# A change to a kernel

A Trainium2 kernel in raw Bass. Each change is traced through the code before it is run; then its result is given, and at the end why.

## The inputs

From the reference program:

~~~python
D_MODEL = 1024
BATCH = 1
SEQ = 256
DEPTH = 2
N_HEADS = 16
HEAD_DIM = D_MODEL // N_HEADS
ROPE_DIM = HEAD_DIM // 4
ROPE_THETA = 500000.0
NSA_KV_HEADS = 4
NSA_GROUP = N_HEADS // NSA_KV_HEADS
CMP_BLOCK = 32
CMP_STRIDE = 16
CMP_HIDDEN = 256
SEL_BLOCK = 64
SEL_TOPK = 16
WINDOW = 512
NSA_Q_CHUNK = 128
NSA_Q_DIM = N_HEADS * HEAD_DIM
NSA_KV_DIM = NSA_KV_HEADS * HEAD_DIM
NSA_IN = NSA_Q_DIM + 6 * NSA_KV_DIM + 3 * N_HEADS
MOBA_BLOCK = 256
MOBA_TOPK = 3
MOBA_Q_CHUNK = 64
D_FF = -(-8 * D_MODEL // (3 * 256)) * 256
ALPHA = (2 * DEPTH) ** 0.25
BETA = (8 * DEPTH) ** -0.25
N_NSA = (DEPTH + 1) // 2
N_MOBA = DEPTH // 2
LN_EPS = 1e-5
LARGE = 1e30
kernel_name = 'hybrid_nsa_moba_deepnorm'
~~~

The reference program's inputs, by name, type and shape:

~~~text
x: float32 [1, 256, 1024]
positions: int32 [1, 256]
nsa_w_in: float32 [1, 1024, 2608]
nsa_w_o: float32 [1, 1024, 1024]
nsa_ck_pos: float32 [1, 32, 64]
nsa_ck_w1: float32 [1, 2048, 256]
nsa_ck_w2: float32 [1, 256, 64]
nsa_cv_pos: float32 [1, 32, 64]
nsa_cv_w1: float32 [1, 2048, 256]
nsa_cv_w2: float32 [1, 256, 64]
moba_w_in: float32 [1, 1024, 3072]
moba_w_o: float32 [1, 1024, 1024]
ffn_wg: float32 [2, 1024, 2816]
ffn_wu: float32 [2, 1024, 2816]
ffn_wd: float32 [2, 2816, 1024]
ln1_g: float32 [2, 1024]
ln1_b: float32 [2, 1024]
ln2_g: float32 [2, 1024]
ln2_b: float32 [2, 1024]
~~~

## The kernel

This version passes the check below. Parts that the changes do not touch are left out, as marked.

~~~python
import math
from contextlib import ExitStack
import numpy as np
import concourse.bass as bass
from concourse import mybir
S = 256
D = 1024
HD = 64
NH = 16
KV = 4
HALF = 2
P = 128
KT = D // P
FF = 2816
FC = 256
NFC = FF // FC
CB = 32
CS = 16
NCMP = (S - CB) // CS + 1
HID = 256
ROPE = HD // 4
THETA = 500000.0
ALPHA = (2 * 2) ** 0.25
EPS = 1e-5
SCALE = HD ** -0.5
NEG = -1e30
UNIT = 2048
RAW = 3
SLOTS = 4
NSA_CHUNKS = 5
MOBA_CHUNKS = 6
U_NSA = 0
U_WO0 = U_NSA + 2 * NSA_CHUNKS
U_FF0 = U_WO0 + 4
U_MOBA = U_FF0 + 3 * NFC
U_WO1 = U_MOBA + 2 * MOBA_CHUNKS
U_FF1 = U_WO1 + 4
UNITS = U_FF1 + 3 * NFC
NSA_JOBS = 16
MOBA_JOBS = 8
JOBS = NSA_JOBS + MOBA_JOBS
def build(nc, x_rows, x_cols, stream, w_gates, w1, w2, cpos, positions, norms, out):
# ... lines 43 to 46 left out
    ALU = mybir.AluOpType
    ACT = mybir.ActivationFunctionType
    AX = mybir.AxisListType
    with ExitStack() as ctx:
        def sb(name, shape, dt=f32):
            return ctx.enter_context(nc.sbuf_tensor(name, shape, dt))
        def sem(name):
            return ctx.enter_context(nc.semaphore(name))
# ... lines 55 to 60 left out
        kk = sb("kk", [P, 8, S])
# ... lines 62 to 117 left out
        ps = ctx.enter_context(nc.psum_tensor("ps", [P, 8, 512], f32))
# ... lines 119 to 137 left out
        evac = sem("evac")
        roped = sem("roped")
        twice_ready = sem("twice_ready")
        turned = sem("turned")
        set_a = sem("set_a")
        set_v = sem("set_v")
# ... lines 144 to 178 left out
        h_lo_ready = sem("h_lo_ready")
        sums_done = sem("sums_done")
        var_ready = sem("var_ready")
        rstd_ready = sem("rstd_ready")
        x_ready = sem("x_ready")
        xT_done = sem("xT_done")
        v_step = sem("v_step")
        g_step = sem("g_step")
        stored = sem("stored")
        block = ctx.enter_context(nc.Block())
        SMALL = 6
        A_X, A_O0, A_N0, A_N1, A_O1 = 4, 12, 16, 20, 28
        KC, VC, Q0, Q1, KS, KW, MQ0, MQ1, MK0, MK1 = range(10)
        X_QUARTERS = ((0, 0), (1, 0), (0, 1), (1, 1))
        def nsa_job(i):
            t, branch = i // 2, i % 2
            s = branch * KV + t // 2
            return t, s, (64 * s, 64 * s), branch == 0, branch == 1
        def moba_job(i):
            return i, i, (128 * i, 128 * i + 64), True, True
        NSA = dict(jobs=NSA_JOBS, job=nsa_job, j0=0, a0=A_X, u=U_WO0)
        MOBA = dict(jobs=MOBA_JOBS, job=moba_job, j0=NSA_JOBS, a0=A_N1, u=U_WO1)
        MOBA_BANKS = [0, 2, 0, 2, 6, 6]
        CHUNK_BANKS = ((3, 1), (0, 3))
        AT_ONCE = 4
        TURN_UNITS = 3 * AT_ONCE
        SUM_BANK = [(2, 3, 0, 1), (4, 5, 6, 7)] * 2
        TURN_BANK = [(4, 5, 6, 7), (0, 1, 4, 5)] * 2
        PIECES = (((0, 1), (1, 2), (2, 4)), ((0, 2), (2, 4)))
        WARM_UP = 25
        OUT_PIECES = ((0, 0, 512), (0, 512, 1024), (1, 0, 512), (1, 512, 768), (1, 768, 1024))
        def open_piece(u, n):
            return 2 * u + n
        def last_piece(u, n):
            return n == len(PIECES[u]) - 1
        acc_flat = ps[:, :, :].rearrange("p b n -> p (b n)")
        x_cols_raw = twice[:, :, :, :, :].rearrange("p h g t d -> p h (g t d)")
        def x_quarter(of, q):
            half, part = X_QUARTERS[q]
            return of[:, half, 512 * part:512 * (part + 1)]
        a_hi_flat = a_hi[:, :, :, :].rearrange("p h k r -> p h (k r)")
        a_lo_flat = a_lo[:, :, :, :].rearrange("p h k r -> p h (k r)")
        set_ps = ps[:, 4:6, :].rearrange("p b (t r) -> p (b t) r", r=S)
        hT_ps = ps[:, 2, :].rearrange("p (h t r) -> p h t r", h=HALF, t=2)
        def s_bank(b, h):
            return 2 * (1 - b) + h
        def out_ps(t):
            return ps[:, 6 + t % 2, 0:S].rearrange("p (h r) -> p h r", h=HALF)
        win_ps = ps[:, 2:4, :].rearrange("p b (t r) -> p (b t) r", r=S)
        def set_target(k, lo, hi):
            if k in (Q0, Q1, MQ0, MQ1):
                i = k % 2 if k >= MQ0 else k - Q0
                return qT[lo:hi, 4 * i:4 * i + 4, :]
            i = (k - KS) if k < MQ0 else k - MK0
            return kk[lo:hi, 4 * i:4 * i + 4, :]
        @block.sync
        def _(sp):
            def load_x(q):
                sp.dma_start(x_quarter(x_cols_raw, q), x_quarter(x_cols, q)).then_inc(xT_in[q], 16)
            def load_piece(u, n):
                k0, k1 = PIECES[u][n]
                at = slice(512 * k0, 512 * k1)
                landed = raw_in[u] if last_piece(u, n) else piece_in[open_piece(u, n)]
                sp.dma_start(raw[:, u, at], stream[u, :, at]).then_inc(landed, 16)
            load_x(0)
            load_x(1)
            load_piece(0, 2)
            load_x(2)
            load_piece(1, 0)
            load_x(3)
            load_piece(1, 1)
            sp.dma_start(raw[:, 2, :], stream[2]).then_inc(raw_in[2], 16)
            sp.dma_start(pos_i[:, :], positions).then_inc(small_in, 16)
            sp.dma_start(wg_raw[:, :, :], w_gates).then_inc(small_in, 16)
            sp.dma_start(cpos_sb[:, :, :], cpos).then_inc(small_in, 16)
            sp.dma_start(w2k_sb[:, :, 0, :], w2[:, 0, :, :]).then_inc(small_in, 16)
            sp.dma_start(w2k_sb[:, :, 1, :], w2[:, 0, :, :]).then_inc(small_in, 16)
            sp.dma_start(w2v_sb[:, :, :], w2[:, 1, :, :]).then_inc(small_in, 16)
            with sp.Fori(1, UNITS // RAW) as t:
                for s in range(RAW):
                    sp.wait_ge(lo_ready, (t - 1) * RAW + s + 1)
                    unit = stream[bass.ds(t * RAW + s, 1), :, :].rearrange("a p n -> (a p) n")
                    sp.dma_start(raw[:, s, :], unit).then_inc(raw_in[s], 16)
            for n, (half, lo, hi) in enumerate(OUT_PIECES):
                sp.wait_ge(x_ready, 12 + n + 1)
                sp.dma_start(out[half, :, lo:hi], x[:, half, lo:hi]).then_inc(stored, 16)
            sp.wait_ge(stored, 16 * len(OUT_PIECES))
        @block.gpsimd
        def _(gp):
            steps = [0]
            def link(ins):
                steps[0] += 1
                ins.then_inc(g_step, 1)
                gp.wait_ge(g_step, steps[0])
            nc.gpsimd.memset(minus_half[:, :], -0.5).then_inc(warm, 1)
            freqs = np.power(np.float32(THETA), -np.arange(0, ROPE, 2, dtype=np.float32) / np.float32(ROPE))
            for j in range(ROPE // 2):
                nc.gpsimd.memset(inv[:, j:j + 1], float(freqs[j]))
                nc.gpsimd.memset(inv[:, 8 + j:9 + j], float(freqs[j]))
            nc.gpsimd.memset(phase[:, :, 0:8], 0.0)
            nc.gpsimd.memset(phase[:, 0, 8:16], 0.25)
            nc.gpsimd.memset(phase[:, 1, 8:16], math.pi / 2)
            nc.gpsimd.memset(row_ok[:, :], 1.0)
            nc.gpsimd.memset(own_head[:, :], 1.0)
            nc.gpsimd.memset(causal[:, :, :], 0.0)
            nc.gpsimd.memset(cmp_mask[:, :, :], 0.0)
            nc.gpsimd.memset(hidT[:, :, :, :, :], 0.0)
            nc.gpsimd.memset(kcz[:, :, :, :], 0.0)
            nc.gpsimd.memset(hid_rows[:, :], 0.0)
            nc.gpsimd.memset(ident_b[:, :], 0.0)
            link(nc.gpsimd.memset(ident[:, :], 0.0))
            for m in (ident, ident_b):
                nc.gpsimd.affine_select(out=m[:, :], in_=m[:, :], compare_op=ALU.not_equal, fill=1.0, base=0,
                                        pattern=[[-1, P]], channel_multiplier=1)
            nc.gpsimd.affine_select(out=causal[:, :, :], in_=causal[:, :, :], compare_op=ALU.is_ge, fill=NEG,
                                    base=0, pattern=[[0, 2], [-1, P]], channel_multiplier=1)
            nc.gpsimd.affine_select(out=cmp_mask[:, :, :], in_=cmp_mask[:, :, :], compare_op=ALU.is_ge, fill=NEG,
                                    base=1 - CB, pattern=[[P, HALF], [-CS, 16]], channel_multiplier=1)
            nc.gpsimd.affine_select(out=row_ok[:, :], in_=row_ok[:, :], compare_op=ALU.is_ge, fill=0.0,
                                    base=1 - CB, pattern=[[P, HALF]], channel_multiplier=1)
            link(nc.gpsimd.affine_select(out=own_head[:, :], in_=own_head[:, :], compare_op=ALU.is_ge, fill=0.0,
                                         base=0, pattern=[[-16, 8]], channel_multiplier=1))
            nc.gpsimd.affine_select(out=own_head[:, :], in_=own_head[:, :], compare_op=ALU.is_ge, fill=0.0,
                                    base=15, pattern=[[16, 8]], channel_multiplier=-1).then_inc(consts, 1)
            def load_gain(l):
                gp.dma_start(gain[:, 0, :], norms[l, 0:1, :].to_broadcast([P, D])).then_inc(gain_in, 16)
                gp.dma_start(gain[:, 1, :], norms[l, 1:2, :].to_broadcast([P, D])).then_inc(gain_in, 16)
            def roots(l):
                for half in range(HALF):
                    gp.wait_ge(var_ready, 2 * l + half + 1)
                    nc.gpsimd.tensor_tensor(rstd[:, l, half:half + 1], var_eps[:, l, half:half + 1],
                                            minus_half[:, :], ALU.pow).then_inc(rstd_ready, 1)
            def rows_done(sets, doubled):
                gp.wait_ge(turned, sets)
                gp.wait_ge(twice_ready, doubled)
            rows_done(Q1 + 1, 2)
            load_gain(0)
            roots(0)
            gp.wait_ge(x_ready, 4)
            load_gain(1)
            roots(1)
            rows_done(MK1 + 1, 2)
            load_gain(2)
            roots(2)
            gp.wait_ge(x_ready, 12)
            load_gain(3)
            roots(3)
        @block.scalar
        def _(act):
            units = [0]
            def copy(dst, src, scale=1.0):
                return nc.scalar.activation(dst, src, ACT.Copy, scale=scale)
            def round_unit(u, later=0):
                act.wait_ge(raw_in[u % RAW], 16 * TURN_UNITS // RAW * later + 16 * (u // RAW + 1))
                if u >= SLOTS:
                    act.wait_ge(w_used, TURN_UNITS * later + (u - SLOTS + 1))
                copy(w_hi[:, u % SLOTS, :], raw[:, u % RAW, :]).then_inc(hi_ready, 1)
            def round_to(end):
                for u in range(units[0], end):
                    round_unit(u)
                units[0] = max(units[0], end)
            def write_twice(b, lo, hi):
                for t in range(2):
                    last = copy(twice[:, :, lo:hi, t, :],
                                rows[:, b, :, HD * lo:HD * hi].rearrange("p h (g d) -> p h g d", d=HD))
                return last
            def copy_set(k):
                act.wait_ge(turned, k + 1)
                copy(set_target(k, 0, HD), (win_ps if k == KW else set_ps)[0:HD]).then_inc(set_a, 1)
            for n in range(2):
                at = slice(512 * n, 512 * (n + 1))
                act.dma_start(raw[:, 0, at], stream[0, :, at]).then_inc(piece_in[n], 16)
            act.wait_ge(warm, 1)
            copy(cmp_stat[:, 3, 0:1], minus_half[:, :])
            def x_hi(q):
                act.wait_ge(xT_in[q], 16)
                copy(x_quarter(a_hi_flat, q), x_quarter(x_cols_raw, q)).then_inc(a_hi_ready, 1)
            def part_hi(u, n):
                k0, k1 = PIECES[u][n]
                at = slice(512 * k0, 512 * k1)
                if last_piece(u, n):
                    act.wait_ge(raw_in[u], 16)
                else:
                    act.wait_ge(piece_in[open_piece(u, n)], 16)
                copy(w_hi[:, u, at], raw[:, u, at]).then_inc(hi_ready if last_piece(u, n) else piece_hi, 1)
            x_hi(0)
            part_hi(0, 0)
# ... lines 366 to 376 left out
            def load_w1(piece):
                at = slice(CS // 2 * (piece % 2), CS // 2 * (piece % 2 + 1))
                act.dma_start(w1_sb[:, piece // 2, at], w1[:, piece // 2, at]).then_inc(w1_in, 16)
            load_w1(0)
            act.wait_ge(small_in, 16 * SMALL)
            copy(wg_hi[:, :, :], wg_raw[:, :, :]).then_inc(wg_hi_ready, 1)
            load_w1(1)
            act.wait_ge(w_used, 2)
            copy(rows[:, 0, :, :], ps[:, 0:2, :]).then_inc(evac, 1)
            round_to(5)
            load_w1(2)
            load_w1(3)
            act.wait_ge(evac, 1)
            act.wait_ge(a_lo_ready, A_X)
            write_twice(0, 4, 8)
            act.wait_ge(roped, 1)
            write_twice(0, 0, 4).then_inc(twice_ready, 1)
            act.wait_ge(w_used, 4)
            copy(rows[:, 1, :, :], ps[:, 2:4, :], SCALE).then_inc(evac, 1)
            round_to(6)
            act.wait_ge(gatesT_done, 1)
            act.wait_ge(consts, 1)
            copy(hid_rows[0:48, :], ps[0:48, 0, 0:S]).then_inc(gatesT_ready, 1)
            round_to(8)
            copy_set(Q0)
            act.wait_ge(gates_done, 1)
            nc.scalar.activation(gates[:, :, :, :].rearrange("p h n c -> p h (n c)"),
# ... lines 404 to 406 left out
            act.wait_ge(w_used, 6)
            copy(rows[:, 0, :, :], ps[:, 0:2, :], SCALE).then_inc(evac, 1)
            round_to(10)
            act.wait_ge(hid_done, 1)
            for kv in range(2):
                at = slice(HD * kv, HD * kv + KV * NCMP)
                last = nc.scalar.activation(hid_rows[at, :], ps[at, 6, 0:HID], ACT.Gelu_apprx_tanh)
            last.then_inc(hid_rows_ready, 1)
            copy_set(Q1)
            act.wait_ge(hidT_done, 1)
            copy(hidT[:, :, :, :, 0:NCMP].rearrange("p m k g n -> p (m k) g n"),
                 ps[:, 6, 256:512].rearrange("p (a c) -> p a c", c=64)[:, :, 0:KV * NCMP]
                 .rearrange("p a (g n) -> p a g n", n=NCMP)).then_inc(hid_ready, 1)
            round_to(11)
            act.wait_ge(w_used, 8)
            copy(rows[:, 1, :, :], ps[:, 2:4, :]).then_inc(evac, 1)
            act.wait_ge(roped, 4)
            write_twice(1, 0, 8).then_inc(twice_ready, 1)
            act.wait_ge(s_cmp_ready, 1)
            nc.scalar.activation(e_cmp[:, :, :, :], e_cmp[:, :, :, :], ACT.Exp).then_inc(e_cmp_ready, 1)
            copy_set(KS)
            copy_set(KW)
            round_to(U_WO0 + 2)
            act.wait_ge(e_cmpT_done, 1)
            copy(e_cmpT, ps[:, 1, :].rearrange("p (b h r) -> p b h r", b=2, h=HALF)).then_inc(e_cmpT_ready, 1)
            act.dma_start(x[:, :, :], x_rows).then_inc(x_in, 16)
            def attend(jobs, job, j0, a0, u, evacuate_values):
                def exp(i):
                    b = i % 2
                    act.wait_ge(max_ready, j0 + i + 1)
                    if i >= 2:
                        act.wait_ge(pT_done, j0 + i - 1)
                    for half in range(HALF):
                        keys = P * (half + 1)
# ... lines 441 to 447 left out
                def outputs_hi(i):
                    act.wait_ge(pv_done, j0 + i + 1)
                    t = job(i)[0]
                    copy(a_hi[:, :, t, :], out_ps(t)).then_inc(a_hi_ready, 1)
                exp(0)
                exp(1)
                round_to(u + 2)
                evacuate_values()
                for i in range(jobs):
# ... lines 457 to 461 left out
                    if i >= 2:
                        act.wait_ge(pv_done, j0 + i - 1)
                    copy(probsT[:, i % 2, :], acc_flat[:, 2048:2816]).then_inc(pT_ready, 1)
                    if i + 2 < jobs:
                        exp(i + 2)
# ... lines 467 to 469 left out
            def norm_hi(l, u):
                round_to(u + 2 if l % 2 == 0 else u + 3)
                for half in range(HALF):
                    for part in range(2):
                        act.wait_ge(xT_done, 4 * l + 2 * half + part + 1)
                        copy(a_hi[:, half, 4 * part:4 * part + 4, :],
                             ps[:, TURN_BANK[l][2 * half + part], :].rearrange("p (k r) -> p k r", k=4)
                             ).then_inc(a_hi_ready, 1)
                    if half == 0:
                        round_to(u + 4)
            def ffn(u0, c0):
                def silu_of(c, whole):
                    act.wait_ge(w_used, whole)
                    nc.scalar.activation(silu[:, :, :], ps[:, 0:2, 0:FC], ACT.Silu).then_inc(silu_ready, 1)
                def silu_half(half, bank):
                    return nc.scalar.activation(silu[:, half, :], ps[:, bank, 0:FC], ACT.Silu)
                def hidden_hi(c, hi=h_hi):
                    act.wait_ge(hT_done, c0 + c + 1)
                    copy(hi[:, :, :, :], hT_ps).then_inc(h_hi_ready, 1)
                act.wait_ge(first_sums, u0 // U_FF1 + 1)
                silu_half(0, CHUNK_BANKS[0][0]).then_inc(first_silu, 1)
# ... lines 491 to 515 left out
            def nsa_values():
                act.wait_ge(w_used, U_WO0)
                copy(values[:, :, 0:512], ps[:, 6:8, :]).then_inc(evac, 1)
            def moba_values(n):
                act.wait_ge(w_used, U_MOBA + 2 * (4 + n) + 2)
                copy(values[:, :, 512 * n:512 * (n + 1)], ps[:, 6:8, :]).then_inc(evac, 1)
            attend(**NSA, evacuate_values=nsa_values)
            norm_hi(0, U_FF0)
            ffn(U_FF0, 0)
            norm_hi(1, U_MOBA)
            for n in range(MOBA_CHUNKS - 1):
# ... lines 527 to 531 left out
                if n in (2, 3):
                    act.wait_ge(turned, MQ0 + n - 1)
                if n < 4:
                    copy(rows[:, b, :, :], ps[:, 2 * b:2 * b + 2, :], SCALE if n < 2 else 1.0).then_inc(evac, 1)
                else:
                    moba_values(0)
# ... lines 538 to 544 left out
        def _(dve):
            steps = [0]
            units = [0]
            def link(ins):
                steps[0] += 1
                ins.then_inc(v_step, 1)
                dve.wait_ge(v_step, steps[0])
            def step(ins):
                steps[0] += 1
                ins.then_inc(v_step, 1)
                return steps[0]
            def minus(dst, a, b):
                return nc.vector.tensor_tensor(dst, a, b, ALU.subtract)
            def rest_of_unit(u, later=0):
                dve.wait_ge(hi_ready, TURN_UNITS * later + (u + 1))
                minus(w_lo[:, u % SLOTS, :], raw[:, u % RAW, :], w_hi[:, u % SLOTS, :].bitcast(f32)).then_inc(lo_ready, 1)
            def rest_of_quarter(u, n):
                at = slice(512 * n, 512 * (n + 1))
                if n == 0:
                    dve.wait_ge(hi_ready, u + 1)
                ins = minus(w_lo[:, u % SLOTS, at], raw[:, u % RAW, at], w_hi[:, u % SLOTS, at].bitcast(f32))
                if n == 3:
                    ins.then_inc(lo_ready, 1)
                    units[0] = u + 1
            def rest_to(end):
                for u in range(units[0], end):
                    rest_of_unit(u)
                units[0] = max(units[0], end)
            def rotate(b, chunks, count, heads):
                dve.wait_ge(evac, chunks)
                r = rows[:, b, :, 0:heads * HD].rearrange("p h (n d) -> p h n d", d=HD)
                t, u = turn[:, 0, :, 0:heads, :], turn[:, 1, :, 0:heads, :]
                def wide(table, lo, hi):
                    return table[:, :, lo:hi].unsqueeze(2).to_broadcast([P, HALF, heads, hi - lo])
                nc.vector.tensor_tensor(t, r[:, :, :, 0:16], wide(cos2, 0, 16), ALU.mult)
                nc.vector.tensor_tensor(u[:, :, :, 0:8], r[:, :, :, 8:16], wide(sin2, 0, 8), ALU.mult)
                link(nc.vector.tensor_tensor(u[:, :, :, 8:16], r[:, :, :, 0:8], wide(sin2, 8, 16), ALU.mult))
                nc.vector.tensor_tensor(r[:, :, :, 0:16], t, u, ALU.add).then_inc(roped, 1)
                dve.wait_ge(roped, count)
            def copy_set(k):
                dve.wait_ge(turned, k + 1)
                nc.vector.tensor_copy(set_target(k, HD, P), (win_ps if k == KW else set_ps)[HD:P]).then_inc(set_v, 1)
            def x_lo(q):
                dve.wait_ge(a_hi_ready, q + 1)
                minus(x_quarter(a_lo_flat, q), x_quarter(x_cols_raw, q),
                      x_quarter(a_hi_flat, q).bitcast(f32)).then_inc(a_lo_ready, 1)
            def part_lo(u, n):
                k0, k1 = PIECES[u][n]
                at = slice(512 * k0, 512 * k1)
                if last_piece(u, n):
                    dve.wait_ge(hi_ready, u + 1)
                else:
                    dve.wait_ge(piece_hi, open_piece(u, n) + 1)
                minus(w_lo[:, u, at], raw[:, u, at],
                      w_hi[:, u, at].bitcast(f32)).then_inc(lo_ready if last_piece(u, n) else piece_lo, 1)
            nc.vector.memset(warm_in[:, :], 1.0).then_inc(warm_in_ready, 1)
            x_lo(0)
# ... lines 602 to 618 left out
            ROUND = 1.5 * 2.0 ** 23
# ... lines 620 to 627 left out
            LIMIT = 3.1415925
# ... lines 629 to 639 left out
            for kv, k in ((0, KC), (1, VC)):
                dve.wait_ge(turned, k + 1)
                for part in range(2):
                    lo = HD * part
                    src = ps[lo:lo + HD, 4 + 2 * kv:6 + 2 * kv, :].rearrange("p b (g n j) -> p j (b g) n", n=16, j=CS)
                    last = nc.vector.tensor_tensor(
                        blocks[lo:lo + HD, kv, :, :, :], src[:, :, :, part:part + NCMP],
                        cpos_sb[lo:lo + HD, kv, :].unsqueeze(2).unsqueeze(3).to_broadcast([HD, CS, KV, NCMP]), ALU.add)
                last.then_inc(set_v, 1)
            rest_to(6)
            rotate(1, 2, 2, 8)
            rest_to(7)
            copy_set(Q0)
            rest_to(9)
            rotate(0, 3, 3, 8)
            rest_to(10)
            copy_set(Q1)
            dve.wait_ge(hid_ready, 1)
            for m in range(2):
# ... lines 659 to 663 left out
            for part in range(2):
                lo = HD * part
                nc.vector.tensor_copy(kcz[lo:lo + HD, :, part, :],
                                      ps[lo:lo + HD, 1, 0:64].rearrange("p (g n) -> p g n", g=KV))
            for hb in range(2):
                last = nc.vector.tensor_tensor(
                    vcz[:, hb, :, :], ps[:, 1, 64 * (hb + 1):64 * (hb + 2)].unsqueeze(1).to_broadcast([P, 8, HD]),
                    own_head[:, :].unsqueeze(2).to_broadcast([P, 8, HD]), ALU.mult)
            last.then_inc(kv_cmp_ready, 1)
            rest_to(11)
            dve.wait_ge(s_cmpT_done, 1)
            nc.vector.tensor_copy(s_cmpT, ps[:, 0, :].rearrange("p (b h r) -> p b h r", b=2, h=HALF)).then_inc(s_cmpT_ready, 1)
            dve.wait_ge(s_cmp_done, 1)
            link(nc.vector.tensor_tensor(
                e_cmp[:, :, :, :], ps[:, 1, :].rearrange("p (h n c) -> p h n c", h=HALF, c=16),
                cmp_mask[:, :, :].unsqueeze(2).to_broadcast([P, HALF, NH, 16]), ALU.add))
            rotate(1, 4, 4, 8)
            link(nc.vector.tensor_reduce(cmp_stat[:, 0, :].rearrange("p (h n) -> p h n", h=HALF), e_cmp, AX.X, ALU.max))
            minus(e_cmp, e_cmp, cmp_stat[:, 0, :].rearrange("p (h n) -> p h n", h=HALF).unsqueeze(3)
                  .to_broadcast([P, HALF, NH, 16])).then_inc(s_cmp_ready, 1)
            copy_set(KS)
            copy_set(KW)
            dve.wait_ge(e_cmp_ready, 1)
            link(nc.vector.tensor_reduce(cmp_stat[:, 1, :].rearrange("p (h n) -> p h n", h=HALF), e_cmp, AX.X, ALU.add))
            link(nc.vector.reciprocal(cmp_stat[:, 2, :], cmp_stat[:, 1, :]))
            dve.wait_ge(gates_ready, 1)
            by_head = cmp_stat[:, 2:4, :].rearrange("p s (h n) -> p s h n", h=HALF)
            link(nc.vector.tensor_tensor(by_head[:, 1], by_head[:, 0], gates[:, :, :, 0], ALU.mult))
            link(nc.vector.tensor_tensor(by_head[:, 0], by_head[:, 1],
                                         row_ok[:, :].unsqueeze(2).to_broadcast([P, HALF, NH]), ALU.mult))
            nc.vector.tensor_tensor(e_cmp[:, :, :, :], e_cmp[:, :, :, :], by_head[:, 0].unsqueeze(3).to_broadcast([P, HALF, NH, 16]),
                                    ALU.mult).then_inc(e_cmp_scaled, 1)
            def attend(jobs, job, j0, a0, u):
                def row_maxima(i):
                    b = i % 2
                    dve.wait_ge(s_ready, j0 + i + 1)
                    for half in range(HALF):
                        keys = P * (half + 1)
                        last = nc.vector.tensor_reduce(
                            neg_max[:, j0 + i, half, :],
                            ps[:, s_bank(b, 0):s_bank(b, 1) + 1, P * half:P * half + keys], AX.X, ALU.max, negate=True)
                    last.then_inc(max_ready, 1)
                def scale_probs(i):
                    dve.wait_ge(p_ready, j0 + i + 1)
                    link(nc.vector.reciprocal(coef[:, j0 + i, :, :], sums[:, j0 + i, :, :]))
                    for half in range(HALF):
                        keys = P * (half + 1)
                        for h in range(2):
                            at = slice(2 * P * half + h * keys, 2 * P * half + (h + 1) * keys)
                            one_over_sum = coef[:, j0 + i, half, h:h + 1]
                            if j0 == 0:
                                gate = gates[:, half, i // 2 * 2 + h, 1 + i % 2:2 + i % 2]
                                last = nc.vector.tensor_scalar(probs[:, i % 2, at], probs[:, i % 2, at],
                                                               one_over_sum, gate, ALU.mult, ALU.mult)
                            else:
                                last = nc.vector.tensor_scalar(probs[:, i % 2, at], probs[:, i % 2, at],
                                                               one_over_sum, None, ALU.mult)
                    last.then_inc(p_scaled, 1)
                def outputs_lo(i):
                    t = job(i)[0]
                    dve.wait_ge(a_hi_ready, a0 + t + 1)
                    minus(a_lo[:, :, t, :], out_ps(t), a_hi[:, :, t, :].bitcast(f32)).then_inc(a_lo_ready, 1)
# ... lines 726 to 746 left out
                def quarter_sums(half, part):
                    if half == 1 and (part == 1 or l % 2 == 0):
                        dve.wait_ge(w_used, u - 1 + part)
                    else:
                        dve.wait_ge(sums_done, 5 * (l // 2) + 2 * (l % 2) + 2 * half + part + 1)
                def add_residual(half, part):
                    at = slice(512 * part, 512 * (part + 1))
                    quarter_sums(half, part)
                    return step(nc.vector.scalar_tensor_tensor(x[:, half, at], x[:, half, at], ALPHA,
                                                               ps[:, SUM_BANK[l][2 * half + part], :], ALU.mult, ALU.add))
                def quarter_statistics(half, part):
                    dve.wait_ge(v_step, add_residual(half, part))
                    return step(nc.vector.bn_stats(bn[:, part, :], x[:, half, 512 * part:512 * (part + 1)]))
                def last_quarter_statistics(half):
                    dve.wait_ge(v_step, quarter_statistics(half, 1))
                    aggregated = step(nc.vector.bn_aggr(mean_var[:, l, half, :], bn[:, :, :].rearrange("p a b -> p (a b)")))
                    dve.wait_ge(v_step, aggregated)
                    nc.vector.tensor_scalar(var_eps[:, l, half:half + 1], mean_var[:, l, half, 1:2],
                                            EPS, None, ALU.add).then_inc(var_ready, 1)
# ... lines 766 to 778 left out
                def columns_lo(half, part):
                    dve.wait_ge(a_hi_ready, a0 + 2 * half + part + 1)
                    minus(a_lo[:, half, 4 * part:4 * part + 4, :],
                          ps[:, TURN_BANK[l][2 * half + part], :].rearrange("p (k r) -> p k r", k=4),
                          a_hi[:, half, 4 * part:4 * part + 4, :].bitcast(f32)).then_inc(a_lo_ready, 1)
# ... lines 784 to 803 left out
                def hidden(c):
                    dve.wait_ge(silu_ready, c0 + c + 1)
                    nc.vector.tensor_tensor(h_rows[:, :, :], silu[:, :, :], ps[:, 0:2, FC:2 * FC],
                                            ALU.mult).then_inc(h_ready, 1)
                def hidden_lo(c, hi=h_hi, lo=h_lo):
                    dve.wait_ge(h_hi_ready, c0 + c + 1)
                    minus(lo[:, :, :, :], hT_ps, hi[:, :, :, :].bitcast(f32)).then_inc(h_lo_ready, 1)
                def hidden_half(half, bank):
                    return nc.vector.tensor_tensor(h_rows[:, half, :], silu[:, half, :], ps[:, bank, FC:2 * FC], ALU.mult)
# ... lines 813 to 858 left out
        def _(pe):
            def product(dst, hi, lo, m_hi, m_lo, start, stop):
                nc.tensor.matmul(dst, hi, m_hi, start=start, stop=False)
                nc.tensor.matmul(dst, hi, m_lo, start=False, stop=False)
                return nc.tensor.matmul(dst, lo, m_hi, start=False, stop=stop)
            def rows_by_weights(u, unit, half, bank, tiles=range(4)):
                s = u % SLOTS
                for k in tiles:
                    at = slice(512 * k, 512 * (k + 1))
                    kt = 4 * unit + k
                    last = product(ps[:, bank, :], a_hi[:, half, kt, :], a_lo[:, half, kt, :],
                                   w_hi[:, s, at], w_lo[:, s, at], start=kt == 0, stop=kt == KT - 1)
                return last
            def one_unit(u, unit, banks, halves=(0, 1), count=None):
                pe.wait_ge(lo_ready, (u if count is None else count) + unit + 1)
                for half in halves:
                    last = rows_by_weights(u + unit, unit, half, banks[half])
                if 1 in halves:
                    last.then_inc(w_used, 1)
            def chunk(u, banks, count=None):
                for unit in range(2):
                    one_unit(u, unit, banks, count=count)
            def turn_x(l, half):
                for part in range(2):
                    pe.wait_ge(x_ready, 4 * l + 2 * half + part + 1)
                    for k in range(4 * part, 4 * part + 4):
                        at = 512 * TURN_BANK[l][2 * half] + P * k
                        last = nc.tensor.transpose(acc_flat[:, at:at + P], x[:, half, P * k:P * (k + 1)], ident[:, :])
                    last.then_inc(xT_done, 1)
            def first_chunk(u, ready, l, banks, next_bank):
                for half in range(HALF):
# ... lines 890 to 895 left out
                    if half == 0:
# ... lines 897 to 902 left out
                        rows_by_weights(u + 2, 0, 0, next_bank, tiles=range(2, 4))
            def set_free(k):
                if k > Q0:
                    pe.wait_ge(set_a, k - 2)
                pe.wait_ge(set_v, k)
            def turn_rows(k, b):
                for t in range(4):
                    for half in range(HALF):
                        last = nc.tensor.transpose(set_ps[:, t, P * half:P * (half + 1)],
                                                   rows[:, b, half, P * t:P * (t + 1)], ident[:, :])
                last.then_inc(turned, 1)
            def turn_twice(g0, dst):
                for g in range(KV):
                    for half in range(HALF):
                        last = nc.tensor.transpose(dst[:, g, P * half:P * (half + 1)],
                                                   twice[:, half, g0 + g, :, :].rearrange("p t d -> p (t d)"), ident[:, :])
                last.then_inc(turned, 1)
            pe.wait_ge(warm_in_ready, 1)
            for _ in range(WARM_UP):
# ... lines 922 to 933 left out
            pe.wait_ge(consts, 1)
            pe.wait_ge(twice_ready, 1)
            turn_twice(0, set_ps)
            turn_twice(4, ps[:, 6:8, :].rearrange("p b (t r) -> p (b t) r", r=S))
            pe.wait_ge(wg_lo_ready, 1)
            pe.wait_ge(evac, 1)
            for k in range(KT):
                last = product(ps[0:48, 0, 0:S], wg_hi[:, k, :], wg_lo[:, k, :], a_hi[:, :, k, :], a_lo[:, :, k, :],
# ... lines 942 to 946 left out
            rows_by_weights(4, 0, 0, 0).then_inc(w_used, 1)
            pe.wait_ge(roped, 2)
            set_free(Q0)
            turn_rows(Q0, 1)
# ... lines 951 to 961 left out
            last.then_inc(hid_done, 1)
            pe.wait_ge(roped, 3)
            set_free(Q1)
            turn_rows(Q1, 0)
            pe.wait_ge(evac, 2)
            one_unit(6, 0, (2, 3), halves=(0,))
            pe.wait_ge(hid_rows_ready, 1)
# ... lines 969 to 973 left out
            pe.wait_ge(rep_ready, 1)
            pe.wait_ge(evac, 3)
            for m in range(2):
                nc.tensor.matmul(ps[:, 1, 0:64], w2k_sb[:, m, :, :].rearrange("p t d -> p (t d)"),
# ... lines 978 to 983 left out
            one_unit(6, 1, (2, 3), halves=(0,))
            pe.wait_ge(set_a, 2)
            pe.wait_ge(set_v, Q1 + 1)
            pe.wait_ge(kv_cmp_ready, 1)
            for t in range(8):
                on, at = 32 * (t % 4), S * (t // 4)
                last = nc.tensor.matmul(ps[on:on + 32, 0, at:at + S], kcz[:, t // 2, :, :].rearrange("p t n -> p (t n)"),
                                        qT[:, t, :], start=True, stop=True)
            last.then_inc(s_cmpT_done, 1)
            one_unit(6, 1, (2, 3), halves=(1,))
            pe.wait_ge(s_cmpT_ready, 1)
            for half in range(HALF):
                for b in range(2):
                    at = 256 * half + P * b
                    last = nc.tensor.transpose(ps[:, 1, at:at + P], s_cmpT[:, b, half, :], ident[:, :])
            last.then_inc(s_cmp_done, 1)
            pe.wait_ge(gates_ready, 1)
            one_unit(8, 0, (6, 7))
            pe.wait_ge(twice_ready, 2)
            turn_twice(0, set_ps)
            pe.wait_ge(evac, 4)
            turn_twice(4, win_ps)
            def scores(job, j0, i):
                q, k = job(i)[:2]
                b = i % 2
                if j0 + i >= 2:
                    pe.wait_ge(p_ready, j0 + i - 1)
                for half in range(HALF):
                    keys = P * (half + 1)
                    for h in range(2):
                        on = slice(HD * h, HD * (h + 1))
                        nc.tensor.matmul(ps[:, s_bank(b, h), P * half:P * half + keys], qT[on, q, P * half:P * (half + 1)],
                                         kk[on, k, 0:keys], start=half == 0, stop=False)
                for h in range(2):
                    diagonal = ps[:, s_bank(b, h), :].rearrange("p (c k) -> p c k", k=S)[:, :, 0:P]
                    last = nc.tensor.matmul(diagonal, ident_b[:, :], causal[:, :, :], start=False, stop=True)
                last.then_inc(s_ready, 1)
# ... lines 1021 to 1034 left out
            def weigh_values(job, j0, i, a0):
# ... lines 1036 to 1044 left out
                for h in range(2):
                    nc.tensor.matmul(dst[HD * h:HD * (h + 1)], values[:, 0, cols[h]:cols[h] + HD],
                                     probsT[:, b, S * h:S * (h + 1)], start=j0 > 0, stop=False)
                for h in range(2):
# ... lines 1049 to 1051 left out
            def attend(jobs, job, j0, a0, u):
                for i in range(jobs):
# ... lines 1054 to 1065 left out
                    if i == 1:
                        pe.wait_ge(evac, NSA_CHUNKS + (MOBA_CHUNKS if j0 > 0 else 0))
                        if j0 == 0:
                            pe.wait_ge(e_cmpT_ready, 1)
# ... lines 1070 to 1072 left out
            def output_weights(u, a0, l):
                for unit in range(2, 4):
                    pe.wait_ge(lo_ready, u + unit + 1)
                    pe.wait_ge(a_lo_ready, a0 + 7)
                    rows_by_weights(u + unit, 1, 0, SUM_BANK[l][unit - 2], tiles=range(3))
                    pe.wait_ge(a_lo_ready, a0 + 8)
                    rows_by_weights(u + unit, 1, 0, SUM_BANK[l][unit - 2], tiles=range(3, 4)).then_inc(sums_done, 1)
                for unit in range(4):
                    if unit == 2:
                        turn_x(l, 0)
                    rows_by_weights(u + unit, unit // 2, 1, SUM_BANK[l][2 + unit % 2]).then_inc(w_used, 1)
            def ffn(u0, c0, ready, l):
                def down_part(s, half, k, hi, lo, start, stop, c):
                    at = slice(1024 * k + 512 * c, 1024 * k + 512 * (c + 1))
                    return product(ps[:, 4 + 2 * half + c, :], hi[:, half, k, :], lo[:, half, k, :],
                                   w_hi[:, s, at], w_lo[:, s, at], start=start, stop=stop)
                def down(s, start):
                    for half in range(HALF):
                        for k in range(2):
                            for c in range(2):
                                last = down_part(s, half, k, h_hi, h_lo, start and k == 0, False, c)
                    last.then_inc(w_used, 1)
                def turn_hidden(c):
                    pe.wait_ge(h_ready, c0 + c + 1)
                    for half in range(HALF):
                        for t in range(2):
                            last = nc.tensor.transpose(hT_ps[:, half, t, :], h_rows[:, half, P * t:P * (t + 1)], ident[:, :])
                    last.then_inc(hT_done, 1)
                def step(c, at, later):
                    chunk(at - 1, (0, 1), count=later + (at - 1))
                    pe.wait_ge(h_lo_ready, c0 + c)
                    pe.wait_ge(lo_ready, later + (at + 2))
                    down((at + 1) % SLOTS, False)
                    turn_hidden(c)
# ... lines 1107 to 1136 left out
                    last.then_inc(sums_done, 1)
                for k in range(2):
                    for cols in range(2):
                        last = down_part(s_before, 1, k, h_hi, h_lo, False, False, cols)
                last.then_inc(w_used, 1)
                for cols in range(2):
                    if cols == 1 and l + 1 < 3:
                        turn_x(l + 1, 0)
                    for k in range(2):
                        last = down_part(s_last, 1, k, last_hi, last_lo, False, k == 1, cols)
                    last.then_inc(sums_done if cols == 0 else w_used, 1)
            one_unit(8, 1, (6, 7), halves=(0,))
            pe.wait_ge(set_a, KW - 1)
            pe.wait_ge(set_v, KW + 1)
            scores(nsa_job, 0, 0)
            pe.wait_ge(e_cmp_scaled, 1)
            for hb in range(2):
                for half in range(HALF):
                    at = P * (2 * hb + half)
                    last = nc.tensor.transpose(ps[:, 1, at:at + P],
                                               e_cmp[:, half, 8 * hb:8 * hb + 8, :].rearrange("p n c -> p (n c)"), ident[:, :])
            last.then_inc(e_cmpT_done, 1)
            rows_by_weights(9, 1, 1, 7, tiles=range(2))
            pe.wait_ge(e_cmpT_ready, 1)
            scores(nsa_job, 0, 1)
            rows_by_weights(9, 1, 1, 7, tiles=range(2, 4)).then_inc(w_used, 1)
# ... lines 1163 to 1165 left out
            for n in range(MOBA_CHUNKS - 1):
                if n == 0:
                    first_chunk(U_MOBA, A_N0, 1, (0, 1), MOBA_BANKS[1])
                elif n == 1:
                    one_unit(U_MOBA + 2, 0, (2, 3), halves=(1,))
                    one_unit(U_MOBA + 2, 1, (2, 3))
                else:
                    pe.wait_ge(evac, NSA_CHUNKS + n - 1)
                    b = MOBA_BANKS[n]
                    chunk(U_MOBA + 2 * n, (b, b + 1))
                if 1 <= n:
                    pe.wait_ge(roped, NSA_CHUNKS - 1 + n)
                    set_free(MQ0 + n - 1)
                    turn_rows(MQ0 + n - 1, (n - 1) % 2)
            scores(moba_job, NSA_JOBS, 0)
            scores(moba_job, NSA_JOBS, 1)
            pe.wait_ge(evac, NSA_CHUNKS + 5)
            chunk(U_MOBA + 2 * 5, (6, 7))
            set_free(MK1 + 1)
            attend(**MOBA)
            output_weights(U_WO1, A_N1, 2)
            ffn(U_FF1, NFC, A_O1, 2)
def _unit(block):
    return block.reshape(-1, P, block.shape[-1]).transpose(1, 0, 2).reshape(P, -1)
def _columns(w, lo, hi):
    return [_unit(w[512 * i:512 * (i + 1), lo:hi]) for i in range(2)]
def _output(w):
    cols = [_columns(w, 512 * c, 512 * (c + 1)) for c in range(2)]
    return [cols[c][tiles] for tiles in range(2) for c in range(2)]
def _network(wg, wu, wd):
    units = []
    for c in range(NFC):
        at = slice(FC * c, FC * (c + 1))
        units += _columns(np.concatenate([wg[:, at], wu[:, at]], axis=1), 0, 2 * FC)
        if c > 0:
            units.append(_unit(wd[FC * (c - 1):FC * c]))
    units.append(_unit(wd[FC * (NFC - 1):]))
    return units
def kernel(x, positions, nsa_w_in, nsa_w_o, nsa_ck_pos, nsa_ck_w1, nsa_ck_w2, nsa_cv_pos, nsa_cv_w1, nsa_cv_w2,
# ... lines 1205 to 1220 left out
    def halves(w):
        return w.reshape(2, CS, HD, -1).transpose(0, 2, 1, 3).reshape(P, CS, -1)
# ... lines 1223 to 1237 left out
    for name, value in arrays.items():
        arrays[name] = np.ascontiguousarray(value)
        ins[name] = nc.dram_tensor(name, arrays[name].shape, mybir.dt.from_np(arrays[name].dtype),
                                   kind="ExternalInput").ap()
    out = nc.dram_tensor("out", [HALF, P, D], mybir.dt.float32, kind="ExternalOutput").ap()
# ... lines 1243 to 1247 left out
~~~

## The check

Each version is built for the chip and then run in the instruction-level simulator with its race detector on. The run must end, and the outputs must be finite and agree with the reference within bounds. A version can fail by a data race, a semaphore race, a deadlock, NaN or inf, wrong values, a read of memory that it has not written, or a refusal by the build. The simulator fills memory that was never written with NaN and refuses most reads of bytes that still belong to an earlier tile.

## Change 1, to the kernel above

~~~diff
--- before.py
+++ after.py
@@ -188,7 +188,7 @@
         block = ctx.enter_context(nc.Block())
         SMALL = 6
         A_X, A_O0, A_N0, A_N1, A_O1 = 4, 12, 16, 20, 28
-        KC, VC, Q0, Q1, KS, KW, MQ0, MQ1, MK0, MK1 = range(10)
+        KC, VC, Q0, Q1, KS, MQ0, MQ1, MK0, MK1 = range(9)
         X_QUARTERS = ((0, 0), (1, 0), (0, 1), (1, 1))
         def nsa_job(i):
             t, branch = i // 2, i % 2
@@ -224,12 +224,11 @@
             return 2 * (1 - b) + h
         def out_ps(t):
             return ps[:, 6 + t % 2, 0:S].rearrange("p (h r) -> p h r", h=HALF)
-        win_ps = ps[:, 2:4, :].rearrange("p b (t r) -> p (b t) r", r=S)
         def set_target(k, lo, hi):
             if k in (Q0, Q1, MQ0, MQ1):
-                i = k % 2 if k >= MQ0 else k - Q0
+                i = k - MQ0 if k >= MQ0 else k - Q0
                 return qT[lo:hi, 4 * i:4 * i + 4, :]
-            i = (k - KS) if k < MQ0 else k - MK0
+            i = k - MK0
             return kk[lo:hi, 4 * i:4 * i + 4, :]
         @block.sync
         def _(sp):
@@ -308,16 +307,15 @@
                     gp.wait_ge(var_ready, 2 * l + half + 1)
                     nc.gpsimd.tensor_tensor(rstd[:, l, half:half + 1], var_eps[:, l, half:half + 1],
                                             minus_half[:, :], ALU.pow).then_inc(rstd_ready, 1)
-            def rows_done(sets, doubled):
+            def rows_done(sets):
                 gp.wait_ge(turned, sets)
-                gp.wait_ge(twice_ready, doubled)
-            rows_done(Q1 + 1, 2)
+            rows_done(KS + 1)
             load_gain(0)
             roots(0)
             gp.wait_ge(x_ready, 4)
             load_gain(1)
             roots(1)
-            rows_done(MK1 + 1, 2)
+            rows_done(MK1 + 1)
             load_gain(2)
             roots(2)
             gp.wait_ge(x_ready, 12)
@@ -344,7 +342,11 @@
                 return last
             def copy_set(k):
                 act.wait_ge(turned, k + 1)
-                copy(set_target(k, 0, HD), (win_ps if k == KW else set_ps)[0:HD]).then_inc(set_a, 1)
+                copy(set_target(k, 0, HD), set_ps[0:HD]).then_inc(set_a, 1)
+            def copy_keys():
+                act.wait_ge(turned, KS + 1)
+                copy(kk[0:HD, 0:8:2, :], set_ps[0:HD])
+                copy(kk[HD:P, 0:8:2, :], set_ps[0:HD]).then_inc(set_a, 1)
             for n in range(2):
                 at = slice(512 * n, 512 * (n + 1))
                 act.dma_start(raw[:, 0, at], stream[0, :, at]).then_inc(piece_in[n], 16)
@@ -420,12 +422,9 @@
             round_to(11)
             act.wait_ge(w_used, 8)
             copy(rows[:, 1, :, :], ps[:, 2:4, :]).then_inc(evac, 1)
-            act.wait_ge(roped, 4)
-            write_twice(1, 0, 8).then_inc(twice_ready, 1)
             act.wait_ge(s_cmp_ready, 1)
             nc.scalar.activation(e_cmp[:, :, :, :], e_cmp[:, :, :, :], ACT.Exp).then_inc(e_cmp_ready, 1)
-            copy_set(KS)
-            copy_set(KW)
+            copy_keys()
             round_to(U_WO0 + 2)
             act.wait_ge(e_cmpT_done, 1)
             copy(e_cmpT, ps[:, 1, :].rearrange("p (b h r) -> p b h r", b=2, h=HALF)).then_inc(e_cmpT_ready, 1)
@@ -583,7 +582,11 @@
                 dve.wait_ge(roped, count)
             def copy_set(k):
                 dve.wait_ge(turned, k + 1)
-                nc.vector.tensor_copy(set_target(k, HD, P), (win_ps if k == KW else set_ps)[HD:P]).then_inc(set_v, 1)
+                nc.vector.tensor_copy(set_target(k, HD, P), set_ps[HD:P]).then_inc(set_v, 1)
+            def copy_keys():
+                dve.wait_ge(turned, KS + 1)
+                nc.vector.tensor_copy(kk[0:HD, 1:8:2, :], set_ps[HD:P])
+                nc.vector.tensor_copy(kk[HD:P, 1:8:2, :], set_ps[HD:P]).then_inc(set_v, 1)
             def x_lo(q):
                 dve.wait_ge(a_hi_ready, q + 1)
                 minus(x_quarter(a_lo_flat, q), x_quarter(x_cols_raw, q),
@@ -681,8 +684,7 @@
             link(nc.vector.tensor_reduce(cmp_stat[:, 0, :].rearrange("p (h n) -> p h n", h=HALF), e_cmp, AX.X, ALU.max))
             minus(e_cmp, e_cmp, cmp_stat[:, 0, :].rearrange("p (h n) -> p h n", h=HALF).unsqueeze(3)
                   .to_broadcast([P, HALF, NH, 16])).then_inc(s_cmp_ready, 1)
-            copy_set(KS)
-            copy_set(KW)
+            copy_keys()
             dve.wait_ge(e_cmp_ready, 1)
             link(nc.vector.tensor_reduce(cmp_stat[:, 1, :].rearrange("p (h n) -> p h n", h=HALF), e_cmp, AX.X, ALU.add))
             link(nc.vector.reciprocal(cmp_stat[:, 2, :], cmp_stat[:, 1, :]))
@@ -999,10 +1001,9 @@
             last.then_inc(s_cmp_done, 1)
             pe.wait_ge(gates_ready, 1)
             one_unit(8, 0, (6, 7))
-            pe.wait_ge(twice_ready, 2)
-            turn_twice(0, set_ps)
-            pe.wait_ge(evac, 4)
-            turn_twice(4, win_ps)
+            pe.wait_ge(roped, 4)
+            set_free(KS)
+            turn_rows(KS, 1)
             def scores(job, j0, i):
                 q, k = job(i)[:2]
                 b = i % 2
@@ -1146,8 +1147,8 @@
                         last = down_part(s_last, 1, k, last_hi, last_lo, False, k == 1, cols)
                     last.then_inc(sums_done if cols == 0 else w_used, 1)
             one_unit(8, 1, (6, 7), halves=(0,))
-            pe.wait_ge(set_a, KW - 1)
-            pe.wait_ge(set_v, KW + 1)
+            pe.wait_ge(set_a, KS - 1)
+            pe.wait_ge(set_v, KS + 1)
             scores(nsa_job, 0, 0)
             pe.wait_ge(e_cmp_scaled, 1)
             for hb in range(2):
~~~

### Trace

1. Hunks in order.
- Set names: `KW` goes, so `MQ0..MK1` become 5..8.
- `win_ps` (banks 2-3) goes, and `set_target` gets new indices into `qT` and `kk`.
- gpsimd: `rows_done` waits on `turned` only, with `KS + 1` and then `MK1 + 1`.
- ACT: `copy_set` always reads `set_ps` (banks 4-5), and `copy_keys` is new. The `write_twice(1, 0, 8)` call goes with its wait and its `twice_ready` increment.
- DVE: the same `copy_set` change, with its own `copy_keys`.
- PE: two `turn_twice` calls and the waits `twice_ready` 2 and `evac` 4 go. `roped` 4, `set_free(KS)` and `turn_rows(KS, 1)` come in. The waits before `scores` use `KS`.

2. Which head lands where? Before, `write_twice(1, 0, 8)` put head g of `rows[:,1]` twice side by side. `turn_twice(0, ...)` fed `kk` 0..3 and `turn_twice(4, ...)` fed `kk` 4..7, so the `kk` index equals the head 0..7 on both partition halves. Now `turn_rows` transposes columns `P*t:P*(t+1)`. Tile t has head 2t on partitions 0-63 and head 2t+1 on 64-127. ACT writes `kk[0:HD, 0:8:2, :]` and `kk[HD:P, 0:8:2, :]` from `set_ps[0:HD]`: tiles 0,1,2,3 go to 0,2,4,6. DVE writes 1,3,5,7 from `set_ps[HD:P]`. All 8 indices on both halves are covered. For job 0, s = 0. For job 15, t = 7 and branch = 1, so s = 4 + 3 = 7, as before.

3. Operand legality. Source and destination are both [64, 4, 256], and the last destination index is 6 or 7, inside 8. The step of 2 is in a later dim and stays inside the partition row. Dim 0 steps one row, which is what the Trainium skill's SBUF page asks for. The output starts at partition 64 while the input starts at 0 (and the reverse on DVE). Each operand takes its own start address, and 0 and 64 are quadrant starts. The DVE copies have one PSUM input, so the two-SBUF-input hang condition does not apply.

4. Could ACT and DVE collide in banks 4-5? ACT reads partitions 0-63 and DVE reads 64-127, in different quadrants. The Trainium skill's PSUM page reports accesses to different quadrants of one bank as clean. PE's next writes there need a `set_free`. Meanwhile PE uses banks 6-7, then 2-3 and 1.

5. Counts for `turned`: KC, VC, Q0, Q1 bring it to 4, and `turn_rows(KS, 1)` to 5. Both `copy_keys` wait for `KS + 1` = 5. `set_v` has 1, 2 from KC and VC, 3, 4 from Q0 and Q1, and 5 from KS. `set_a` has 1, 2, 3. `set_free(KS)` waits for `set_a` 2 and `set_v` 4, so Q1 has left banks 4-5. Before `scores`, PE waits for `set_a` >= 3 and `set_v` >= 5. Those are exactly the two key copies.

6. Each `copy_keys` puts the increment only on its second copy. Could the first still be writing? ACT and DVE queues are strict FIFO by the skill, and its VectorE page describes the pipeline draining before the next op starts. The page warns that this drain is not a visibility fence for a dependent same-engine read. Neither of these two copies reads or writes bytes that the other writes. The reader is PE, behind a semaphore on the second copy. Four of PE's heads rest on first copies, whose writes precede the second copy's completion in the FIFO. The same arrangement carries data in `write_twice` and in the `kcz`/`vcz` block under `last.then_inc`. Some reliance on ordered completion remains, and nothing printed contradicts it.

7. Is `rows[:,1]` ready for PE? `rotate(1, 4, 4, 8)` waits `evac` 4, links its products, then increments `roped` on the final add. PE waits `roped` 4. Columns 16-63 of each head come from ACT's evacuation, ordered through `evac` 4 and then `roped` 4. That chain also replaces the removed `evac` 4 wait: `scores(nsa_job, 0, 0)` has b = 0 and writes banks 2 and 3, which ACT had read before `evac` 4.

8. Deadlock by the new wait? DVE reaches that rotate after `s_cmpT_done` and `s_cmp_done`, both issued earlier by PE. ACT's fourth evacuation waits `w_used` 8, from PE's `one_unit(6, 1, (2, 3), halves=(1,))`, also earlier. ACT then waits `s_cmp_ready`, which follows the DVE rotate. DVE's `copy_keys` needs only `turned` 5. DVE then waits `e_cmp_ready`, which ACT issues before its own `copy_keys`. There is no cycle.

9. The gpsimd side: does `gain` share bytes with `rows` or `twice`? Its allocation is left out. If it shares `rows`, the old pair of waits covered Q1's transposes and ACT's read of `rows[:,1]`. The new reader of `rows[:,1]` is PE, and `turned` 5 covers it, along with rotate and evacuation behind it. `twice` gets no new access. `MK1 + 1` = 9 equals all sets.

10. ACT's next write of `rows[:,1]` is its MoBA evacuation n = 1. ACT has already waited `turned` 5 in `copy_keys`, so the transposes have finished reading.

11. MoBA renumbering. `set_target(MQ0)` gives i = 0 and MQ1 gives 1. `k % 2` would have been wrong with MQ0 = 5, but it is replaced. MK0 and MK1 give 0 and 1. n = 1: `set_free(5)` waits `set_a` 3 and `set_v` 5, met. n = 2: ACT waits `turned` 6, reached after MQ0. n = 3: 7. n = 4: `set_free(8)` waits 6 and 8. The last, `set_free(9)`, waits `set_a` 7 and `set_v` 9, and the totals are 3 + 4 and 5 + 4. `roped` still reaches the same values.

12. MoBA key writes: ACT overwrites `kk[0:HD]` slots that DVE wrote for odd heads. PE's `set_free` took `set_v` 5 before the transpose that ACT awaits, and score reads precede on PE. The overwrite is ordered. Parts of `attend` are left out and not relied on for the verdict.

13. Weighing: no fault was followed to an end. The riskiest access is `scores` reading `kk[64:128]` even heads, now written by ACT across partitions. It is closed by `pe.wait_ge(set_a, KS - 1)` = 3, with DVE's half closed by `set_v` 5. The head mapping and all counts agree, so the forecast is that this version passes.

Verdict before the run: it passes the check (chance of passing: 90 in 100).

### Result

The version passed the check.

## Why change 1 passed

A near version failed with a data race:

~~~text
PsumBankConflict: PSUM bank conflict (core 0): Activation READ(ps) and the earlier DVE READ(ps) both use PSUM bank 4, partitions 0-31, and nothing orders them: the earlier instruction is DVE instruction #67 and engine Activation is only synchronized with DVE instructions through #66.
Prior Instruction I-1053 : DVE TensorCopy wait:S[turned]>=5 out=[dt.float32@kk_set+131072:[[2048, 64], [512, 4], [1, 256]]] in=[dt.float32@ps_set+2048:[[4096, 64], [1, 1024]]] 
Current Instruction I-283 : ACT Activation wait:S[turned]>=5 out=[dt.float32@kk_set:[[2048, 64], [512, 4], [1, 256]]] in=[dt.float32@ps_set+2048:[[4096, 64], [1, 1024]], 0, 1, 0] func=ActivationFunctionType.Copy 
~~~

From that version to this one:

~~~diff
--- before.py
+++ after.py
@@ -347,5 +347,5 @@
                 act.wait_ge(turned, KS + 1)
                 copy(kk[0:HD, 0:8:2, :], set_ps[0:HD])
-                copy(kk[0:HD, 1:8:2, :], set_ps[HD:P]).then_inc(set_a, 1)
+                copy(kk[HD:P, 0:8:2, :], set_ps[0:HD]).then_inc(set_a, 1)
             for n in range(2):
                 at = slice(512 * n, 512 * (n + 1))
@@ -586,5 +586,5 @@
             def copy_keys():
                 dve.wait_ge(turned, KS + 1)
-                nc.vector.tensor_copy(kk[HD:P, 0:8:2, :], set_ps[0:HD])
+                nc.vector.tensor_copy(kk[0:HD, 1:8:2, :], set_ps[HD:P])
                 nc.vector.tensor_copy(kk[HD:P, 1:8:2, :], set_ps[HD:P]).then_inc(set_v, 1)
             def x_lo(q):
~~~

The easiest place to break is the new pair of `copy_keys`. Both engines leave on `turned` 5, nothing orders them with each other, and both read `set_ps`, banks 4-5. What keeps them apart is the source partitions. Both ACT copies read `set_ps[0:HD]`, the second through `copy(kk[HD:P, 0:8:2, :], set_ps[0:HD])`. Both DVE copies read `set_ps[HD:P]`, the first through `nc.vector.tensor_copy(kk[0:HD, 1:8:2, :], set_ps[HD:P])`. The lane change is made on the `kk` side instead, and the four destinations do not overlap.

The near version split the work by destination half. Its first DVE copy, `kk[HD:P, 0:8:2, :]` from `set_ps[0:HD]`, is I-1053: output offset 131072 is partition 64 and the input starts at partition 0. ACT's `copy(kk[0:HD, 0:8:2, :], set_ps[0:HD])` is I-283, with the same input. The message reports bank 4, partitions 0-31, with ACT synchronized only through DVE #66. Two reads suffice. The rule stands in the message and in the Trainium skill's PSUM page: two engines may not use one bank and quadrant at once, reads included.

The counts hold too: PE enters `scores` after `set_a` 3 and `set_v` 5.

On a chip. No chip run of this version is shown, and a pass in the simulator leaves that open.

The trace in hindsight. The forecast was right. Step 4 decided it, with step 2 for the head mapping and step 5 for the counts.
Step 4, "PE's next writes there need a set_free": false. ACT reads `acc_flat[:, 2048:2816]`, banks 4-5, inside `attend`, before any later `set_free`; the guard is the `set_a` 3 and `set_v` 5 waits before `scores`. Its "Meanwhile PE uses banks 6-7" is false too: `halves=(0,)` uses bank 6 only before those waits.
Step 6, "Four of PE's heads rest on first copies": false. The first copies fill `kk[0:HD]` for all eight.
Step 9 rests on left-out allocations. The pass settles, for the simulator, the doubts of steps 6 and 9.

To carry over. When two engines evacuate the same PSUM banks on one semaphore value, compare the source partitions of every copy by bank and quadrant, reads against reads included; disjoint destinations do not separate them.
